# Attention fill schedule: group-1 keys of the A heads loaded one head earlier, vector-engine loop order rearranged, and the FFN norm root moved ahead of a weight conversion

A Trainium2 kernel in raw Bass, reviewed for correctness before it was run.

## The reference

~~~python
import jax, jax.numpy as jnp
from jax import lax
import numpy as np
D_MODEL = 1024
BATCH = 1
SEQ = 1024
DEPTH = 2
CHUNK = 64
HEAD_DIM = 64
A_HEADS = 8
A_KV_HEADS = 2
A_GROUP = A_HEADS // A_KV_HEADS
A_WINDOW = 128
A_LEFT_CHUNKS = A_WINDOW // CHUNK - 1
ROPE_THETA = 500000.0
ROT_DIM = HEAD_DIM // 4
B_HEADS = 8
B_LEFT_CHUNKS = 8
MAX_REL = 128
N_REL = 2 * MAX_REL + 1
A_Q = A_HEADS * HEAD_DIM
A_KV = A_KV_HEADS * HEAD_DIM
B_W = B_HEADS * HEAD_DIM
QKV_WIDTH = A_Q + 2 * A_KV + 3 * B_W
MIX_WIDTH = A_Q + B_W
QKV_SPLITS = (A_Q, A_Q + A_KV, A_Q + 2 * A_KV, A_Q + 2 * A_KV + B_W, A_Q + 2 * A_KV + 2 * B_W)
D_FF = 2816
CONV_W = 3
PLE_DIM = 256
EPS = 1e-6
NEG_INF = -1e30
kernel_name = "hybrid_swa_sink_chunk_relpos_convffn_ple"
def rmsnorm(x, g):
    xf = x.astype(jnp.float32)
    y = xf * lax.rsqrt(jnp.mean(xf * xf, axis=-1, keepdims=True) + EPS)
    return (y * g.astype(jnp.float32)).astype(x.dtype)
def partial_rope(x):
    s = x.shape[1]
    half = ROT_DIM // 2
    inv_freq = ROPE_THETA ** (-jnp.arange(half, dtype=jnp.float32) * (2.0 / ROT_DIM))
    ang = jnp.arange(s, dtype=jnp.float32)[:, None] * inv_freq[None, :]
    cos = jnp.cos(ang)[:, None, :]
    sin = jnp.sin(ang)[:, None, :]
    xr = x[..., :ROT_DIM].astype(jnp.float32)
    x1, x2 = xr[..., :half], xr[..., half:]
    rot = jnp.concatenate([x1 * cos - x2 * sin, x2 * cos + x1 * sin], axis=-1).astype(x.dtype)
    return jnp.concatenate([rot, x[..., ROT_DIM:]], axis=-1)
def chunk_band(t, n_left):
    b, s, h, d = t.shape
    nc = s // CHUNK
    tc = t.reshape(b, nc, CHUNK, h, d)
    tp = jnp.pad(tc, ((0, 0), (n_left, 0), (0, 0), (0, 0), (0, 0)))
    return jnp.concatenate([tp[:, j:j + nc] for j in range(n_left + 1)], axis=2)
def band_valid(nc, n_left):
    band_len = (n_left + 1) * CHUNK
    src_chunk = jnp.arange(nc)[:, None] - n_left + (jnp.arange(band_len) // CHUNK)[None, :]
    return src_chunk >= 0
def sliding_window_sink_attention(q, k, v, q_gain, k_gain, sinks):
    b, s = q.shape[:2]
    nc = s // CHUNK
    q = partial_rope(rmsnorm(q, q_gain))
    k = partial_rope(rmsnorm(k, k_gain))
    qc = q.reshape(b, nc, CHUNK, A_KV_HEADS, A_GROUP, HEAD_DIM)
    kb = chunk_band(k, A_LEFT_CHUNKS)
    vb = chunk_band(v, A_LEFT_CHUNKS)
    scores = jnp.einsum('bcqkgd,bclkd->bckgql', qc, kb).astype(jnp.float32) * (HEAD_DIM ** -0.5)
    valid = band_valid(nc, A_LEFT_CHUNKS)[None, :, None, None, None, :]
    scores = jnp.where(valid, scores, NEG_INF)
    sink = jnp.broadcast_to(sinks.astype(jnp.float32).reshape(1, 1, A_KV_HEADS, A_GROUP, 1, 1),
                            scores.shape[:-1] + (1,))
    probs = jax.nn.softmax(jnp.concatenate([scores, sink], axis=-1), axis=-1)[..., :-1]
    out = jnp.einsum('bckgql,bclkd->bcqkgd', probs.astype(v.dtype), vb)
    return out.reshape(b, s, A_HEADS * HEAD_DIM)
def chunked_relpos_attention(q, k, v, q_gain, k_gain, rel_table):
    b, s = q.shape[:2]
    nc = s // CHUNK
    band_len = (B_LEFT_CHUNKS + 1) * CHUNK
    q = rmsnorm(q, q_gain)
    k = rmsnorm(k, k_gain)
    qc = q.reshape(b, nc, CHUNK, B_HEADS, HEAD_DIM)
    kb = chunk_band(k, B_LEFT_CHUNKS)
    vb = chunk_band(v, B_LEFT_CHUNKS)
    scores = jnp.einsum('bcqhd,bclhd->bchql', qc, kb).astype(jnp.float32) * (HEAD_DIM ** -0.5)
    rel = (B_LEFT_CHUNKS * CHUNK + jnp.arange(CHUNK))[:, None] - jnp.arange(band_len)[None, :]
    idx = jnp.clip(rel, -MAX_REL, MAX_REL) + MAX_REL
    bias = jnp.transpose(rel_table[idx], (2, 0, 1)).astype(jnp.float32)
    scores = scores + bias[None, None]
    valid = band_valid(nc, B_LEFT_CHUNKS)[None, :, None, None, :]
    scores = jnp.where(valid, scores, NEG_INF)
    probs = jax.nn.softmax(scores, axis=-1)
    out = jnp.einsum('bchql,bclhd->bcqhd', probs.astype(v.dtype), vb)
    return out.reshape(b, s, B_HEADS * HEAD_DIM)
def conv_gated_mlp(x, w_up, conv_w, conv_b, w_down):
    s = x.shape[1]
    h = x @ w_up
    hp = jnp.pad(h, ((0, 0), (CONV_W - 1, 0), (0, 0)))
    hc = conv_b + hp[:, 0:s] * conv_w[0]
    for j in range(1, CONV_W):
        hc = hc + hp[:, j:j + s] * conv_w[j]
    a, g = jnp.split(hc, 2, axis=-1)
    return (jax.nn.silu(g) * a) @ w_down
def setup_inputs(seed: int = 0) -> dict:
    key = jax.random.key(seed)
    ks = jax.random.split(key, 20)
    f32 = jnp.float32
    nrm = lambda k, shape, scale: jax.random.normal(k, shape, f32) * scale
    gain = lambda k, shape: 1.0 + 0.02 * jax.random.normal(k, shape, f32)
    return {
        "x": nrm(ks[0], (BATCH, SEQ, D_MODEL), 1.0),
        "p": nrm(ks[1], (DEPTH, BATCH, SEQ, PLE_DIM), 1.0),
        "attn_norm": gain(ks[2], (DEPTH, D_MODEL)),
        "w_qkv": nrm(ks[3], (DEPTH, D_MODEL, QKV_WIDTH), D_MODEL ** -0.5),
        "a_q_norm": gain(ks[4], (DEPTH, HEAD_DIM)),
        "a_k_norm": gain(ks[5], (DEPTH, HEAD_DIM)),
        "a_sinks": nrm(ks[6], (DEPTH, A_HEADS), 0.5),
        "b_q_norm": gain(ks[7], (DEPTH, HEAD_DIM)),
        "b_k_norm": gain(ks[8], (DEPTH, HEAD_DIM)),
        "b_rel_bias": nrm(ks[9], (DEPTH, N_REL, B_HEADS), 0.5),
        "w_o": nrm(ks[10], (DEPTH, MIX_WIDTH, D_MODEL), MIX_WIDTH ** -0.5),
        "ffn_norm": gain(ks[11], (DEPTH, D_MODEL)),
        "w_up": nrm(ks[12], (DEPTH, D_MODEL, 2 * D_FF), D_MODEL ** -0.5),
        "conv_w": nrm(ks[13], (DEPTH, CONV_W, 2 * D_FF), CONV_W ** -0.5),
        "conv_b": nrm(ks[14], (DEPTH, 2 * D_FF), 0.02),
        "w_down": nrm(ks[15], (DEPTH, D_FF, D_MODEL), D_FF ** -0.5),
        "ple_norm": gain(ks[16], (DEPTH, D_MODEL)),
        "w_ple_gate": nrm(ks[17], (DEPTH, D_MODEL, D_MODEL), D_MODEL ** -0.5),
        "w_ple_proj": nrm(ks[18], (DEPTH, PLE_DIM, D_MODEL), PLE_DIM ** -0.5),
    }
def reference(x, p, attn_norm, w_qkv, a_q_norm, a_k_norm, a_sinks, b_q_norm, b_k_norm,
              b_rel_bias, w_o, ffn_norm, w_up, conv_w, conv_b, w_down, ple_norm,
              w_ple_gate, w_ple_proj):
    b, s, _ = x.shape
    h = x
    for i in range(DEPTH):
        hn = rmsnorm(h, attn_norm[i])
        qkv = hn @ w_qkv[i]
        aq, ak, av, bq, bk, bv, _rest = jnp.split(qkv, QKV_SPLITS + (QKV_WIDTH,), axis=-1)
        ya = sliding_window_sink_attention(
            aq.reshape(b, s, A_HEADS, HEAD_DIM),
            ak.reshape(b, s, A_KV_HEADS, HEAD_DIM),
            av.reshape(b, s, A_KV_HEADS, HEAD_DIM),
            a_q_norm[i], a_k_norm[i], a_sinks[i])
        yb = chunked_relpos_attention(
            bq.reshape(b, s, B_HEADS, HEAD_DIM),
            bk.reshape(b, s, B_HEADS, HEAD_DIM),
            bv.reshape(b, s, B_HEADS, HEAD_DIM),
            b_q_norm[i], b_k_norm[i], b_rel_bias[i])
        h = h + jnp.concatenate([ya, yb], axis=-1) @ w_o[i]
        h = h + conv_gated_mlp(rmsnorm(h, ffn_norm[i]), w_up[i], conv_w[i], conv_b[i], w_down[i])
        gate = jax.nn.sigmoid(rmsnorm(h, ple_norm[i]) @ w_ple_gate[i])
        h = h + (p[i] @ w_ple_proj[i]) * gate
    return h
_drawn_inputs = setup_inputs
def setup_inputs(seed=0):
    import zlib
    import numpy as np
    out = dict(_drawn_inputs(seed))
    spreads = {}
    factors = {'attn_norm': 8.0,
     'a_q_norm': 8.0,
     'a_k_norm': 8.0,
     'a_sinks': 8.0,
     'b_q_norm': 8.0,
     'b_k_norm': 8.0,
     'ffn_norm': 3.129,
     'conv_b': 3.12,
     'ple_norm': 47.288}
    for name, (base, spread) in spreads.items():
        noise = np.random.default_rng([zlib.crc32(name.encode()), seed]).standard_normal(out[name].shape)
        drawn = base * np.exp(spread * noise) if base else spread * noise
        out[name] = __import__('jax').numpy.asarray(drawn.astype(out[name].dtype))
    for name, factor in factors.items():
        out[name] = (out[name] * factor).astype(out[name].dtype)
    return out
~~~

## The kernel before

This version passed the check below.

Parts that the change does not touch are left out, as marked.

~~~python
import concourse.bass as bass
from concourse import mybir
from contextlib import ExitStack
DEPTH, SEQ, D_MODEL = 2, 1024, 1024
P = 128
TT = SEQ // P
KT = D_MODEL // P
HD = 64
A_HEADS, A_KV, B_HEADS = 8, 2, 8
A_GROUP = A_HEADS // A_KV
A_Q, A_K, A_V = 0, 512, 640
B_Q, B_K, B_V = 768, 1280, 1792
QKV = 2304
D_FF = 2816
FT = D_FF // P
PLE = 256
EPS = 1e-6
BIG = 1e30
HALF = 512
QC = 384
QCHUNKS = QKV // QC
QK_HEADS = (QCHUNKS - 1) * QC // HD
WIN_B = 640
WIN_A = 192
EXT = 768
SLOTS = QCHUNKS * 4 + 8 + (FT // 2) * 6 + 10
RAW_DMAS = 16 * (SLOTS // 2)
FFN_GROUPS = FT // 2
FFN_LOOP = (FFN_GROUPS - 1) // 2
B_ITEMS, A_ITEMS = B_HEADS * TT, A_HEADS * TT
ITEMS = B_ITEMS + A_ITEMS
PT_ACT, PT_DVE = B_ITEMS + A_ITEMS // 4, B_HEADS * 4 + A_ITEMS // 4
B_FILLS, A_FILLS = B_HEADS * 4, A_KV * 2 + A_HEADS * 2
# ... lines 34 to 38 left out
ROW = TT - 1
UPS, PAIRS, DOWNS = 4 * FFN_GROUPS, 2 * FFN_GROUPS, 2 * TT * FFN_GROUPS
CONSTS = 16 * 7
FILLS = B_FILLS + A_FILLS
XFILLS = 4 * KT
def window(kind, t):
    if kind == "B":
        return P * min(5, t + 1), 0
    return (WIN_A, HD) if t else (P, P)
def key_tiles(kind, t):
    if kind == "B":
        return [(j, max(0, t - 4) + j) for j in range(min(5, t + 1))]
    return [(0, t - 1), (1, t)] if t else [(1, 0)]
def fills(kind, head):
    new_keys = kind == "B" or head % A_GROUP == 0
    return [(x, half) for x in (("k", "q") if new_keys else ("q",)) for half in range(2)]
def fill_number(kind, head):
    return sum(len(fills(kind, x)) for x in range(head))
def fills_at(kind, head, t):
    return [f for f in range(len(fills(kind, head))) if t == (f if kind == "B" else f // 2 * 2)]
def kv(kind, head):
    return head % 2 if kind == "B" else head // A_GROUP % 2
def depth(kind):
    return (2, 1, 3, 2, 1, 1) if kind == "B" else (4, 4, 4, 4, 2, 2)
def trunk(nc, x, p_cols, w_qkv, w_o, w_up, w_down, w_gate, w_proj, norm_cols, conv_cols,
          a_gains, a_sinks, b_cols, bias_rows, ident_in, cos_in, sin_in, out):
    F, R = mybir.dt.float32, mybir.dt.float32r
    ALU, ACT, AX = mybir.AluOpType, mybir.ActivationFunctionType, mybir.AxisListType
    ds = bass.ds
    ctx = ExitStack()
    with ctx:
        def sb(name, shape, dt=F, stack=ctx):
            return stack.enter_context(nc.sbuf_tensor(name, shape, dt))
        def sem(name):
            return ctx.enter_context(nc.semaphore(name))
# ... lines 74 to 81 left out
        gains_a = sb("gains_a", [P, DEPTH * 2, HD])
        sinks = sb("sinks", [P, DEPTH * A_HEADS])
        qk_cols = sb("qk_cols", [P, DEPTH * 2 + 2])
        q_sum = sb("q_sum", [P, TT, QK_HEADS])
# ... lines 86 to 92 left out
        mask_a = sb("mask_a", [P, WIN_A])
        sink_g = sb("sink_g", [P, A_HEADS])
        neg_sink = sb("neg_sink", [P, A_HEADS])
        neg_max = sb("neg_max", [P, 2, TT])
        den = sb("den", [P, 2, TT])
# ... lines 98 to 106 left out
        probsT = sb("probsT", [P, 2, WIN_B])
        q_nat = sb("q_nat", [P, 2, TT, 2, HD])
        k_nat = sb("k_nat", [P, 2, TT, 2, HD])
        v_nat = sb("v_nat", [P, 2, TT, HD])
# ... lines 111 to 137 left out
        ps = ctx.enter_context(nc.psum_tensor("ps", [P, 8, HALF], F))
# ... lines 139 to 141 left out
        ext_rows = nc.dram_tensor("ext_rows", [DEPTH * B_HEADS, EXT], F).ap()
        toeplitz = bass.AP(tensor=ext_rows.tensor, offset=127,
                           ap=[[EXT, DEPTH * B_HEADS], [-1, HD], [1, WIN_B - HD]])
        skewed = nc.dram_tensor("bias_skewed", [DEPTH * B_HEADS, HD, WIN_B - HD], F).ap()
# ... lines 146 to 234 left out
        C_LOW, C_USED, C_COPIED, C_SUMS, C_HEADS, C_WO, C_CONV, C_ACT, C_DN, C_GATE, C_ROPE, C_FILL = 2, 2, 8, 2, 2, 8, 2, 2, 16, 2, 1, 8
# ... lines 236 to 239 left out
        def _(sp):
            sp.dma_start(ident[:, :], ident_in).then_inc(s_x_loaded, 16)
            sp.dma_start(h[:, :, :], x.rearrange("b (t p) d -> p (b t) d", p=P)).then_inc(s_x_loaded, 16)
            for dst, src in ((ncols, norm_cols), (ccols, conv_cols), (gains_a, a_gains), (sinks, a_sinks),
                             (cosb, cos_in), (sinb, sin_in)):
                sp.dma_start(dst[:], src).then_inc(s_consts_loaded, 16)
            sp.dma_start(qk_cols[:, 0:DEPTH * 2], b_cols).then_inc(s_consts_loaded, 16)
            with sp.Fori(0, DEPTH) as L:
                def load(slot, c, i, dst, src):
                    sp.wait_ge(s_w_low_ready, L * SLOTS + i * c + (slot + 1))
                    sp.dma_start(dst, src).then_inc(raw_loaded[slot % 2], 16)
                def rows2(slot, cols):
                    return w_raw[:, slot % 2, 0:2 * cols].rearrange("p (k n) -> p k n", k=2)
                def tiled(src):
                    return src.rearrange("a (k p) n -> p (a k) n", p=P)
                with sp.Fori(0, QCHUNKS) as i:
# ... lines 256 to 305 left out
        def _(pool):
# ... lines 307 to 317 left out
            with pool.Fori(0, DEPTH) as L:
                def low(slot, c=0, i=0):
                    pool.wait_ge(s_w_high_ready, L * SLOTS + i * c + (slot + 1))
                    nc.gpsimd.tensor_tensor(w_hl[:, slot % 2, 1, :], w_raw[:, slot % 2, :],
                                            w_hl[:, slot % 2, 0, :].bitcast(F), ALU.subtract) \
                        .then_inc(s_w_low_ready, 1)
                def norm_copy(dst, c0, head):
                    src = qkv[:, :, ds(c0, HD)].unsqueeze(2).to_broadcast([P, TT, 2, HD])
                    r = q_rstd[:, :, ds(head, 1)].unsqueeze(3).to_broadcast([P, TT, 2, HD])
                    return nc.gpsimd.tensor_tensor(dst, src, r, ALU.mult)
                def rotate(i, b):
                    nh, t = A_HEADS + A_KV, i * 2 + (b - 4)
                    v = qkv[:, ds(t, 1), 0:nh * HD].rearrange("p a (h d) -> p (a h) d", d=HD)
                    for h0, h1, kind in ((0, A_HEADS, 0), (A_HEADS, nh, 1)):
                        g = gains_a[:, ds(L * 2 + kind, 1), :].to_broadcast([P, h1 - h0, HD])
                        last = nc.gpsimd.tensor_tensor(v[:, h0:h1], v[:, h0:h1], g, ALU.mult)
# ... lines 334 to 363 left out
                settled(pool)
                with pool.Fori(0, B_HEADS // 2) as i:
                    for b in range(2):
                        pool.wait_ge(s_fill_ready, L * FILLS + i * 8 + (4 * b + C_FILL - 4))
                        settled(pool)
                        norm_copy(k_nat[:, b], i * 128 + (B_K + b * HD), i * 2 + (B_K // HD + b)) \
                            .then_inc(s_kn_ready, 1)
                        norm_copy(q_nat[:, b], i * 128 + (B_Q + b * HD), i * 2 + (B_Q // HD + b)) \
                            .then_inc(s_qn_ready, 1)
                        pool.wait_ge(s_head_done, L * 16 + i * 2 + (b + 1))
                        settled(pool)
                        nc.gpsimd.tensor_copy(v_nat[:, b], qkv[:, :, ds(i * 128 + (B_V + b * HD), HD)]) \
                            .then_inc(s_vn_ready, 1)
                for hd in range(A_HEADS):
                    g = hd // A_GROUP
                    before = B_FILLS + fill_number("A", hd - 1) if hd else B_FILLS - 4
                    pool.wait_ge(s_fill_ready, L * FILLS + (before + C_FILL))
                    if hd % A_GROUP == 0:
                        norm_copy(k_nat[:, g], A_K + g * HD, A_K // HD + g).then_inc(s_kn_ready, 1)
                    norm_copy(q_nat[:, hd % 2], hd * HD, hd).then_inc(s_qn_ready, 1)
                with pool.Fori(0, 2) as i:
                    for j in range(4):
                        low(O0 + j + 1, 4, i)
                for u in range(4):
                    low(U0 + u + 1)
                with pool.Fori(0, FFN_LOOP) as i:
                    for u in range(12):
                        low(FL0 + u + 1, 12, i)
                for slot in range(D10 + 1, SLOTS):
                    low(slot)
        @block.scalar
        def _(act):
# ... lines 396 to 401 left out
            with act.Fori(0, DEPTH) as L:
# ... lines 403 to 414 left out
                def table(function):
                    nc.scalar.activation(warm_out[:, :], warm_in[:, :], function)
                def norm_root(number):
                    act.wait_ge(s_mean_ready, L * 3 + (number + 1))
                    nc.scalar.activation(h_rms[:, :], h_mean[:, :], ACT.Sqrt).then_inc(s_rms_ready, 1)
                def x_high(first, gain):
                    for k in range(KT):
                        act.wait_ge(s_xfill, L * XFILLS + (first + k + 1))
                        settled(act)
                        scale = 1.0 if gain is None else ncols[:, ds(L * 3 * KT + (gain * KT + k), 1)]
# ... lines 425 to 431 left out
                norm_sums(0, range(TT // 2), 0, lambda t: None)
                norm_root(0)
                act.wait_ge(s_rstd_ready, L * 3 + 1)
                def qkv_bank(i, ic, t):
# ... lines 436 to 455 left out
                for t in range(TT):
                    qkv_bank(0, QCHUNKS - 1, t)
                    nc.scalar.activation(qkv[:, t, QKV - QC:], ps[:, t, 0:QC], ACT.Copy, scale=h_rstd[:, t:t + 1]) \
                        .then_inc(s_qkv_copied, 1)
                high(O0 + 1)
                table(ACT.Exp)
                def attend(kind, heads, i, ibase, ic, fbase, fc, first, last):
                    n_items = heads * TT
                    n_s, _, lead_s, lead_e, lead_t, span = depth(kind)
                    def within(first_item):
                        return [n for n in range(first_item, first_item + span) if n < n_items or not last]
                    def fill_high(hd, f, start=False):
                        x, half = fills(kind, hd)[f]
                        col0 = L * 2 if kind == "B" and not (last and hd == heads) else DEPTH * 2
                        act.wait_ge(s_fill_ready, L * FILLS + i * fc + (fbase + fill_number(kind, hd) + f + 1 + C_FILL))
                        settled(act)
                        dst = qs[:, hd % 2] if x == "q" else ks[:, kv(kind, hd), 0]
                        nc.scalar.activation(dst[:, half * HALF:(half + 1) * HALF], fill_bank(kind, hd, f, start), ACT.Copy,
                                             scale=qk_cols[:, ds(col0 + (x == "k"), 1)]) \
                            .then_inc(s_fill_high, 1)
                    def item(n):
                        return L * ITEMS + i * ic + (ibase + n + 1)
                    def exp(n):
                        t, hp = n % TT, n // TT % 2
                        keys, c0 = window(kind, t)
                        act.wait_ge(s_scores_biased, item(n))
                        if n >= n_s or not first:
                            act.wait_ge(s_pt_full, item(n - n_s))
                        nc.scalar.activation(buffer(probs, kind, n)[:, c0:c0 + keys],
# ... lines 485 to 487 left out
                    def copy_p(n):
                        if kind == "A" and n % 4 != 3:
                            return
                        act.wait_ge(s_pt_full, item(n))
                        if n >= n_s or not first:
                            act.wait_ge(s_pv_done, item(n - n_s))
                        if kind == "B":
                            w = min(window(kind, n % TT)[0], HALF)
                            dst, src = buffer(probsT, kind, n)[:, 0:w], ps[:, 4, 0:w]
                        else:
                            dst, src = pair_of(probsT, n), ps[:, pt_bank(kind, n), :]
                        nc.scalar.activation(dst, src, ACT.Copy) \
                            .then_inc(s_pt_act, 1)
                    if first and kind == "B":
                        for f in range(len(fills(kind, 0))):
                            fill_high(0, f, True)
                    if first:
                        for n in range(lead_e):
                            exp(n)
                        for n in range(lead_t):
                            copy_p(n)
                    for n in range(0, n_items, span):
                        t, hd = n % TT, n // TT
                        if hd + 1 < heads or kind == "B":
                            for f in fills_at(kind, hd + 1, t - span):
                                fill_high(hd + 1, f)
# ... lines 514 to 518 left out
                        if kind == "B":
                            for m in within(n + lead_t):
                                copy_p(m)
                        if kind == "A" and t == TT - 2:
                            act.wait_ge(s_den_part, L * A_HEADS + (hd + 1))
                            nc.scalar.activation(sink_e[:, hd % 2, :], sink_e[:, hd % 2, :], ACT.Exp) \
                                .then_inc(s_sink_exp, 1)
                attend("B", 2, 0, 0, 0, 0, 0, True, False)
                with act.Fori(0, B_HEADS // 2 - 2) as i:
                    attend("B", 2, i, 2 * TT, 2 * TT, 8, 8, False, False)
                attend("B", 2, 0, B_ITEMS - 2 * TT, 0, B_FILLS - 8, 0, False, True)
                attend("A", A_HEADS, 0, B_ITEMS, 0, B_FILLS, 0, True, True)
                x_high(KT, None)
                for j in range(7):
                    high(O0 + j + 2)
                table(ACT.Sqrt)
                norm_sums(1, range(TT), TT // 2, lambda t: act.wait_ge(s_wo_added, L * 2 * TT + (TT + t + 1 + C_WO)))
                high(U0 + 1)
                norm_root(1)
                x_high(2 * KT, 1)
                act.wait_ge(s_p_loaded, L * 16 + 16)
                for k in range(2):
                    nc.scalar.activation(pT[:, k, 0, :], pT_raw[:, k, :], ACT.Copy).then_inc(s_p_high, 1)
                def up_group(slot0, sc, ubase, uc, i, group, par):
                    def conv_first(u):
                        m = group * 2 + (u // 2 + u % 2 * FT)
                        act.wait_ge(s_w_used, L * SLOTS + i * sc + (slot0 + u + 1 + C_USED))
                        if u % 2 == 0:
                            act.wait_ge(s_act_ready, L * PAIRS + i * (uc // 2) + (ubase // 2 + u // 2 + 1))
                        settled(act)
                        nc.scalar.activation(hc_g[:, :] if u % 2 else hc_a[:, u // 2, :], pair(u % 2), ACT.Identity,
# ... lines 550 to 572 left out
                for n in range(2):
# ... lines 574 to 582 left out
                    if n == 0:
                        x_high(3 * KT, 2)
                        act.wait_ge(s_dn_added, L * DOWNS + DOWNS + C_DN)
                        norm_sums(2, range(TT // 2), TT // 2 + TT, lambda t: None)
                        norm_root(2)
                        act.wait_ge(s_rstd_ready, L * 3 + 3)
                    for j in (3, 4, 5):
# ... lines 590 to 602 left out
        def _(dve):
# ... lines 604 to 623 left out
            with dve.Fori(0, DEPTH) as L:
# ... lines 625 to 643 left out
                def norm_squares(number, base):
# ... lines 645 to 650 left out
                    dve.wait_ge(s_squares_v, L * TT + (base + TT // 2))
                def x_low(first, gain):
                    for k in range(KT):
                        dve.wait_ge(s_xhigh, L * XFILLS + (first + k + 1))
                        scale = 1.0 if gain is None else ncols[:, ds(L * 3 * KT + (gain * KT + k), 1)]
                        nc.vector.scalar_tensor_tensor(out=xT[:, k, 1, :], in0=pair(k), scalar=scale,
# ... lines 657 to 673 left out
                dve.wait_ge(s_w_used, L * SLOTS + O0 + C_USED)
                nc.vector.tensor_copy(sink_g[:, :], sinks[:, ds(L * A_HEADS, A_HEADS)])
                nc.vector.tensor_scalar(neg_sink[:, :], sinks[:, ds(L * A_HEADS, A_HEADS)], -1.0, None,
                                        ALU.mult).then_inc(s_sinks_set, 1)
                for b in range(2):
                    nc.vector.memset(bias[0:HD, b, WIN_B - HD:WIN_B], BIG)
                    last = nc.vector.memset(bias[HD:P, b, 0:HD], BIG)
                last.then_inc(s_att_set, 1)
                def attend(kind, heads, i, ibase, ic, fbase, fc, first, last):
                    n_items = heads * TT
                    n_s, _, lead_s, lead_e, lead_t, span = depth(kind)
                    def within(first_item):
                        return [n for n in range(first_item, first_item + span) if n < n_items or not last]
                    def fill_low(hd, f, start=False):
                        x, half = fills(kind, hd)[f]
                        col0 = L * 2 if kind == "B" and not (last and hd == heads) else DEPTH * 2
                        dve.wait_ge(s_fill_high, L * FILLS + i * fc + (fbase + fill_number(kind, hd) + f + 1))
                        rows = slice(half * HALF, (half + 1) * HALF)
                        if x == "q":
                            dst = top = qs[HD:P, hd % 2, rows]
                            src, col = fill_bank(kind, hd, f, start)[HD:P], qk_cols[HD:P, ds(col0, 1)]
                        else:
                            dst, top = ks[:, kv(kind, hd), 1, rows], ks[:, kv(kind, hd), 0, rows]
                            src, col = fill_bank(kind, hd, f, start), qk_cols[:, ds(col0 + 1, 1)]
                        nc.vector.scalar_tensor_tensor(out=dst, in0=src, scalar=col, in1=top.bitcast(F),
                                                       op0=ALU.mult, op1=ALU.subtract).then_inc(s_fill_low, 1)
                    def item(n):
                        return L * ITEMS + i * ic + (ibase + n + 1)
                    def add_bias(n):
                        t, hd = n % TT, n // TT
                        keys, c0 = window(kind, t)
                        if kind == "B" and t == 0:
                            dve.wait_ge(bias_loaded[hd % 2],
                                        L * (B_HEADS * 16) + i * 32 + (ibase // (2 * TT) + hd // 2 + 1) * 32)
                        dve.wait_ge(s_scores_ready, item(n if kind == "B" else n // 2 * 2 + 1))
                        if n >= n_s or not first:
                            dve.wait_ge(s_p_ready, item(n - n_s))
                        settled(dve)
# ... lines 712 to 718 left out
                    def copy_p(n):
                        keys = window(kind, n % TT)[0]
                        if kind == "B" and keys <= HALF or kind == "A" and n % 4 != 1:
                            return
                        dve.wait_ge(s_pt_full, item(n))
                        if n >= n_s or not first:
                            dve.wait_ge(s_pv_done, item(n - n_s))
                        if kind == "B":
                            dst, src = buffer(probsT, kind, n)[:, HALF:WIN_B], ps[:, 5, 0:P]
                        else:
                            c = 0 if n % TT > 1 else P
                            dst, src = pair_of(probsT, n)[:, c:], ps[:, pt_bank(kind, n), c:]
                        nc.vector.tensor_copy(dst, src).then_inc(s_pt_dve, 1)
                    def den_count(hd, step):
                        if kind == "B":
                            return L * (B_HEADS + 2 * A_HEADS) + i * 2 + (ibase // TT + hd + 1)
                        return L * (B_HEADS + 2 * A_HEADS) + (B_HEADS + 2 * hd + step)
                    def finish(hd):
                        hp = hd % 2
                        dve.wait_ge(s_pv_done, item(hd * TT + TT - 1))
                        if kind == "A":
                            dve.wait_ge(s_sink_exp, L * A_HEADS + (hd + 1))
                            nc.vector.tensor_tensor(den[:, hp, :], den[:, hp, :], sink_e[:, hp, :], ALU.add) \
                                .then_inc(s_den_ready, 1)
# ... lines 743 to 746 left out
                        nc.vector.tensor_tensor(
                            qkv[:, :, ds(i * (2 * HD) + (q0 + hd * HD), HD)],
                            ps[:, 6 + hp, :].rearrange("p (t d) -> p t d", d=HD),
                            rden[:, :].unsqueeze(2).to_broadcast([P, TT, HD]), ALU.mult) \
                            .then_inc(s_head_done, 1)
                    if first and kind == "B":
                        for f in range(len(fills(kind, 0))):
                            fill_low(0, f, True)
                    if first:
                        for n in range(lead_s):
                            add_bias(n)
                        for n in range(lead_t):
                            copy_p(n)
                    for n in range(0, n_items, span):
                        t, hd = n % TT, n // TT
                        if t == 0 and (hd or not first):
                            finish(hd - 1)
                        late = kind == "A" and len(fills(kind, hd + 1)) == 4
                        if not late:
                            for m in within(n + lead_s):
                                add_bias(m)
                        if hd + 1 < heads or kind == "B":
                            for f in fills_at(kind, hd + 1, t - span):
                                fill_low(hd + 1, f)
                        if late:
                            for m in within(n + lead_s):
                                add_bias(m)
                        for m in within(n + lead_t):
                            copy_p(m)
                        if kind == "A" and t == 4:
                            dve.wait_ge(s_scores_biased, item(hd * TT + TT - 1))
                            nc.vector.tensor_scalar(sink_e[:, hd % 2, :], neg_max[:, hd % 2, :], sink_g[:, hd:hd + 1],
                                                    None, ALU.add).then_inc(s_den_part, 1)
                    if last:
                        finish(heads - 1)
                attend("B", 2, 0, 0, 0, 0, 0, True, False)
                with dve.Fori(0, B_HEADS // 2 - 2) as i:
                    attend("B", 2, i, 2 * TT, 2 * TT, 8, 8, False, False)
                attend("B", 2, 0, B_ITEMS - 2 * TT, 0, B_FILLS - 8, 0, False, True)
                dve.wait_ge(s_sinks_set, L + 1)
                dve.wait_ge(s_pt_full, L * ITEMS + B_ITEMS)
                for n in range(4):
                    last_set = nc.vector.memset(buffer(probs, "A", n)[:, 0:HD], 0.0)
                last_set.then_inc(s_probs_zeroed, 1)
                attend("A", A_HEADS, 0, B_ITEMS, 0, B_FILLS, 0, True, True)
                x_low(KT, None)
                with dve.Fori(0, 2) as i:
# ... lines 794 to 811 left out
                def conv(ubase, uc, i, group, u):
                    m = group * 2 + (u // 2 + u % 2 * FT)
                    dst = hc_g[:, :] if u % 2 else hc_a[:, u // 2, :]
                    number = L * UPS + i * uc + (ubase + u + 1)
                    dve.wait_ge(s_conv_first, number)
                    nc.vector.scalar_tensor_tensor(
                        out=dst[:, 1:], in0=pair(u % 2)[:, :SEQ - 1], scalar=ccols[:, ds(L * (8 * FT) + m + 2 * FT, 1)],
                        in1=dst[:, 1:], op0=ALU.mult, op1=ALU.add).then_inc(s_conv_mid, 1)
                    dve.wait_ge(s_conv_mid, number)
                    nc.vector.scalar_tensor_tensor(
                        out=dst[:, 2:], in0=pair(u % 2)[:, :SEQ - 2], scalar=ccols[:, ds(L * (8 * FT) + m, 1)],
                        in1=dst[:, 2:], op0=ALU.mult, op1=ALU.add).then_inc(s_conv_done, 1)
                def gate(ubase, uc, i, e):
                    dve.wait_ge(s_silu_done, L * PAIRS + i * (uc // 2) + (ubase // 2 + e + 1))
# ... lines 826 to 875 left out
        def _(pe):
# ... lines 877 to 880 left out
            with pe.Fori(0, DEPTH) as L:
                def slot_ready(slot, c=0, i=0):
                    pe.wait_ge(s_w_low_ready, L * SLOTS + i * c + (slot + 1 + C_LOW))
                def transpose_x(first, source, free=None, ready=None):
                    if ready is not None:
                        for t in range(TT):
                            ready(t)
# ... lines 888 to 891 left out
                    for k in range(0 if ready is None else 4, KT):
                        if k < 4 and free is not None:
                            free(k)
                        if k >= 4:
                            pe.wait_ge(s_xlow, L * XFILLS + (first + k - 4 + 1))
                        for t in range(TT):
                            last = nc.tensor.transpose(pair(k)[:, t * P:(t + 1) * P], source(t, k), ident[:, :])
                        last.then_inc(s_xfill, 1)
                def products(dst, lhs, t, k, w, kk, n, first, last):
                    cols = slice(t * P, (t + 1) * P)
                    wh, wl = (w[:, x, kk * n:(kk + 1) * n] for x in range(2))
                    nc.tensor.matmul(dst, lhs[:, k, 0, cols], wh, start=first, stop=False)
                    nc.tensor.matmul(dst, lhs[:, k, 0, cols], wl, start=False, stop=False)
                    return nc.tensor.matmul(dst, lhs[:, k, 1, cols], wh, start=False, stop=last)
                def row_chunk(slot0, c, i, n, bank_free, full, first=None):
                    for j in range(4):
                        slot_ready(slot0 + j, c, i)
                        for t in range(TT):
                            if j == 0:
                                bank_free(t)
                                if first is not None and t % 2 == 0:
                                    pe.wait_ge(s_xlow, L * XFILLS + (first + KT // 2 + t // 2 + 1))
                            for kk in range(2):
                                mm = products(ps[:, t, 0:n], xT, t, 2 * j + kk, w_hl[:, (slot0 + j) % 2], kk, n,
                                              j == 0 and kk == 0, j == 3 and kk == 1)
                            if j == 3 and t < ROW:
                                mm.then_inc(full, 1)
                        mm.then_inc(s_w_used, 1)
                pe.wait_ge(s_gate_added, L * 2 * TT + C_GATE)
                transpose_x(0, lambda t, k: h[:, t, k * P:(k + 1) * P])
                with pe.Fori(0, QCHUNKS) as i:
                    row_chunk(0, 4, i, QC,
                              lambda t: pe.wait_ge(s_qkv_copied, L * QCHUNKS * TT + i * TT + (t + 1)), s_qkv_full, 0)
                pe.wait_ge(s_qkv_copied, L * QCHUNKS * TT + QCHUNKS * TT + C_COPIED)
                settled(pe)
                def attend(kind, heads, i, ibase, ic, fbase, fc, first, last):
                    n_items = heads * TT
                    n_s, n_t, lead_s, _, lead_t, span = depth(kind)
                    def within(first_item):
                        return [n for n in range(first_item, first_item + span) if n < n_items or not last]
                    def fill(hd, f, start=False):
                        x, half = fills(kind, hd)[f]
                        number = L * FILLS + i * fc + (fbase + fill_number(kind, hd) + f)
                        if not start and kind == "B" and f == 0:
                            pe.wait_ge(s_head_done, L * 16 + i * 2 + (ibase // TT + hd + 1))
                        elif not start:
                            pe.wait_ge(s_fill_low, number - (kind == "A"))
                        if x == "q":
                            if half == 0:
                                pe.wait_ge(s_qn_ready, L * 16 + i * 2 + (ibase // TT + hd + 1))
                            src = q_nat[:, hd % 2]
                        else:
                            if half == 0 and kind == "B":
                                pe.wait_ge(s_kn_ready, L * 10 + i * 2 + (ibase // TT + hd + 1))
                            elif half == 0:
                                pe.wait_ge(s_kn_ready, L * 10 + (B_HEADS + hd // A_GROUP + 1))
                            src = k_nat[:, kv(kind, hd)]
                        for t in range(4):
                            done = nc.tensor.transpose(fill_bank(kind, hd, f, start)[:, t * P:(t + 1) * P],
                                                       src[:, 4 * half + t].rearrange("p a d -> p (a d)"), ident[:, :])
                        done.then_inc(s_fill_ready, 1)
                    def item(n):
                        return L * ITEMS + i * ic + (ibase + n + 1)
                    def score(n):
                        t, hd = n % TT, n // TT
                        if t == 0:
                            pe.wait_ge(s_fill_low, L * FILLS + i * fc + (fbase + fill_number(kind, hd + 1)))
                        if kind == "B" and (n >= n_s or not first):
                            pe.wait_ge(s_scores_biased, item(n - n_s))
                        if kind == "A" and n % 2 == 0 and n >= n_s:
                            pe.wait_ge(s_scores_biased, item(n + 1 - n_s))
                        keys, _ = window(kind, t)
                        k0 = (t + 1) * P - keys
                        for c in range(0, keys, HALF):
                            w = min(HALF, keys - c)
                            for part in range(2):
                                done = nc.tensor.matmul(score_bank(kind, n)[:, c:c + w],
                                                        qs[:, hd % 2, t * P:(t + 1) * P],
                                                        ks[:, kv(kind, hd), part, k0 + c:k0 + c + w],
                                                        start=part == 0, stop=part == 1)
                        done.then_inc(s_scores_ready, 1)
                    def copied(n):
                        if kind == "A":
                            if n // 2 % 2:
                                pe.wait_ge(s_pt_act, L * PT_ACT + (B_ITEMS + n // 4 + 1))
                            else:
                                pe.wait_ge(s_pt_dve, L * PT_DVE + (B_HEADS * 4 + n // 4 + 1))
                            return
                        pe.wait_ge(s_pt_act, L * PT_ACT + i * ic + (ibase + n + 1))
# ... lines 981 to 983 left out
                    def transpose_p(n):
                        pe.wait_ge(s_p_ready, item(n))
                        if n >= n_t or not first:
                            copied(n - n_t)
                        for j, _ in key_tiles(kind, n % TT):
# ... lines 989 to 992 left out
                    def values(n):
                        t, hd = n % TT, n // TT
                        copied(n)
                        if kind == "B" and t == 0:
                            pe.wait_ge(s_vn_ready, L * B_HEADS + i * 2 + (ibase // TT + hd + 1))
                        elif t == 0:
                            pe.wait_ge(s_head_done, L * 16 + (B_HEADS + hd + 1))
                        tiles = key_tiles(kind, t)
                        for j, kt in tiles:
                            if kind == "B":
                                v = v_nat[:, kv(kind, hd), kt, :]
                            else:
                                v = qkv[:, kt, A_V + hd // A_GROUP * HD:A_V + (hd // A_GROUP + 1) * HD]
                            done = nc.tensor.matmul(ps[:, 6 + hd % 2, t * HD:(t + 1) * HD],
                                                    buffer(probsT, kind, n)[:, j * P:(j + 1) * P], v,
                                                    start=j == tiles[0][0], stop=j == tiles[-1][0])
                        done.then_inc(s_pv_done, 1)
                    if first and kind == "B":
                        for f in range(len(fills(kind, 0))):
                            fill(0, f, True)
                    if first:
# ... lines 1014 to 1044 left out
                transpose_x(2 * KT, lambda t, k: hs[:, t, k * P:(k + 1) * P],
                            ready=lambda t: pe.wait_ge(s_hs_ready, L * TT + t + 1))
                def up(slot0, sc, ubase, uc, i, first=False):
                    for u in range(4):
                        slot = slot0 + u
# ... lines 1050 to 1104 left out
def kernel(x, p, attn_norm, w_qkv, a_q_norm, a_k_norm, a_sinks, b_q_norm, b_k_norm, b_rel_bias, w_o,
# ... lines 1106 to 1135 left out
    args = [nc.dram_tensor(k, v.shape, mybir.dt.from_np(v.dtype), kind="ExternalInput").ap()
            for k, v in arrays.items()]
    args.append(nc.dram_tensor("out_0", (1, SEQ, D_MODEL), mybir.dt.float32, kind="ExternalOutput").ap())
# ... lines 1139 to 1142 left out
~~~

## The change

The change moves two of the A-head operand fills one head earlier. The second KV group's keys are transposed with head 3's queries, so head 4 no longer needs four fills before its first score. Because a head then waits only for its own two query fills, the vector engine can always do A scores before A fills and finish the previous head afterwards, while in B the fills go first. The square root of the second norm is also issued before the next weight conversion, so that the reciprocal and the scaled activations can start sooner.

~~~diff
--- before.py
+++ after.py
@@ -49,10 +49,12 @@
     if kind == "B":
         return [(j, max(0, t - 4) + j) for j in range(min(5, t + 1))]
     return [(0, t - 1), (1, t)] if t else [(1, 0)]
 def fills(kind, head):
-    new_keys = kind == "B" or head % A_GROUP == 0
-    return [(x, half) for x in (("k", "q") if new_keys else ("q",)) for half in range(2)]
+    q, k = ([(x, half, b) for half in range(2)] for x, b in (("q", head % 2), ("k", kv(kind, head + (kind == "A")))))
+    if kind == "B" or head == 0:
+        return [("k", half, kv(kind, head)) for half in range(2)] + q
+    return q + k if (head + 1) % A_GROUP == 0 and head + 1 < A_HEADS else q
 def fill_number(kind, head):
     return sum(len(fills(kind, x)) for x in range(head))
 def fills_at(kind, head, t):
     return [f for f in range(len(fills(kind, head))) if t == (f if kind == "B" else f // 2 * 2)]
@@ -374,14 +376,15 @@
                         settled(pool)
                         nc.gpsimd.tensor_copy(v_nat[:, b], qkv[:, :, ds(i * 128 + (B_V + b * HD), HD)]) \
                             .then_inc(s_vn_ready, 1)
                 for hd in range(A_HEADS):
-                    g = hd // A_GROUP
                     before = B_FILLS + fill_number("A", hd - 1) if hd else B_FILLS - 4
                     pool.wait_ge(s_fill_ready, L * FILLS + (before + C_FILL))
-                    if hd % A_GROUP == 0:
-                        norm_copy(k_nat[:, g], A_K + g * HD, A_K // HD + g).then_inc(s_kn_ready, 1)
-                    norm_copy(q_nat[:, hd % 2], hd * HD, hd).then_inc(s_qn_ready, 1)
+                    for x, half, b in fills("A", hd):
+                        if half == 0 and x == "k":
+                            norm_copy(k_nat[:, b], A_K + b * HD, A_K // HD + b).then_inc(s_kn_ready, 1)
+                        elif half == 0:
+                            norm_copy(q_nat[:, b], hd * HD, hd).then_inc(s_qn_ready, 1)
                 with pool.Fori(0, 2) as i:
                     for j in range(4):
                         low(O0 + j + 1, 4, i)
                 for u in range(4):
@@ -464,13 +467,13 @@
                     n_s, _, lead_s, lead_e, lead_t, span = depth(kind)
                     def within(first_item):
                         return [n for n in range(first_item, first_item + span) if n < n_items or not last]
                     def fill_high(hd, f, start=False):
-                        x, half = fills(kind, hd)[f]
+                        x, half, b = fills(kind, hd)[f]
                         col0 = L * 2 if kind == "B" and not (last and hd == heads) else DEPTH * 2
                         act.wait_ge(s_fill_ready, L * FILLS + i * fc + (fbase + fill_number(kind, hd) + f + 1 + C_FILL))
                         settled(act)
-                        dst = qs[:, hd % 2] if x == "q" else ks[:, kv(kind, hd), 0]
+                        dst = qs[:, b] if x == "q" else ks[:, b, 0]
                         nc.scalar.activation(dst[:, half * HALF:(half + 1) * HALF], fill_bank(kind, hd, f, start), ACT.Copy,
                                              scale=qk_cols[:, ds(col0 + (x == "k"), 1)]) \
                             .then_inc(s_fill_high, 1)
                     def item(n):
@@ -532,10 +535,10 @@
                 for j in range(7):
                     high(O0 + j + 2)
                 table(ACT.Sqrt)
                 norm_sums(1, range(TT), TT // 2, lambda t: act.wait_ge(s_wo_added, L * 2 * TT + (TT + t + 1 + C_WO)))
+                norm_root(1)
                 high(U0 + 1)
-                norm_root(1)
                 x_high(2 * KT, 1)
                 act.wait_ge(s_p_loaded, L * 16 + 16)
                 for k in range(2):
                     nc.scalar.activation(pT[:, k, 0, :], pT_raw[:, k, :], ACT.Copy).then_inc(s_p_high, 1)
@@ -684,17 +687,17 @@
                     n_s, _, lead_s, lead_e, lead_t, span = depth(kind)
                     def within(first_item):
                         return [n for n in range(first_item, first_item + span) if n < n_items or not last]
                     def fill_low(hd, f, start=False):
-                        x, half = fills(kind, hd)[f]
+                        x, half, b = fills(kind, hd)[f]
                         col0 = L * 2 if kind == "B" and not (last and hd == heads) else DEPTH * 2
                         dve.wait_ge(s_fill_high, L * FILLS + i * fc + (fbase + fill_number(kind, hd) + f + 1))
                         rows = slice(half * HALF, (half + 1) * HALF)
                         if x == "q":
-                            dst = top = qs[HD:P, hd % 2, rows]
+                            dst = top = qs[HD:P, b, rows]
                             src, col = fill_bank(kind, hd, f, start)[HD:P], qk_cols[HD:P, ds(col0, 1)]
                         else:
-                            dst, top = ks[:, kv(kind, hd), 1, rows], ks[:, kv(kind, hd), 0, rows]
+                            dst, top = ks[:, b, 1, rows], ks[:, b, 0, rows]
                             src, col = fill_bank(kind, hd, f, start), qk_cols[:, ds(col0 + 1, 1)]
                         nc.vector.scalar_tensor_tensor(out=dst, in0=src, scalar=col, in1=top.bitcast(F),
                                                        op0=ALU.mult, op1=ALU.subtract).then_inc(s_fill_low, 1)
                     def item(n):
@@ -758,22 +761,23 @@
                         for n in range(lead_t):
                             copy_p(n)
                     for n in range(0, n_items, span):
                         t, hd = n % TT, n // TT
-                        if t == 0 and (hd or not first):
+                        if kind == "B" and t == 0 and (hd or not first):
                             finish(hd - 1)
-                        late = kind == "A" and len(fills(kind, hd + 1)) == 4
-                        if not late:
+                        if kind == "A":
                             for m in within(n + lead_s):
                                 add_bias(m)
                         if hd + 1 < heads or kind == "B":
                             for f in fills_at(kind, hd + 1, t - span):
                                 fill_low(hd + 1, f)
-                        if late:
+                        if kind == "B":
                             for m in within(n + lead_s):
                                 add_bias(m)
                         for m in within(n + lead_t):
                             copy_p(m)
+                        if kind == "A" and t == 0 and hd:
+                            finish(hd - 1)
                         if kind == "A" and t == 4:
                             dve.wait_ge(s_scores_biased, item(hd * TT + TT - 1))
                             nc.vector.tensor_scalar(sink_e[:, hd % 2, :], neg_max[:, hd % 2, :], sink_g[:, hd:hd + 1],
                                                     None, ALU.add).then_inc(s_den_part, 1)
@@ -929,24 +933,24 @@
                     n_s, n_t, lead_s, _, lead_t, span = depth(kind)
                     def within(first_item):
                         return [n for n in range(first_item, first_item + span) if n < n_items or not last]
                     def fill(hd, f, start=False):
-                        x, half = fills(kind, hd)[f]
+                        x, half, b = fills(kind, hd)[f]
                         number = L * FILLS + i * fc + (fbase + fill_number(kind, hd) + f)
                         if not start and kind == "B" and f == 0:
                             pe.wait_ge(s_head_done, L * 16 + i * 2 + (ibase // TT + hd + 1))
                         elif not start:
                             pe.wait_ge(s_fill_low, number - (kind == "A"))
                         if x == "q":
                             if half == 0:
                                 pe.wait_ge(s_qn_ready, L * 16 + i * 2 + (ibase // TT + hd + 1))
-                            src = q_nat[:, hd % 2]
+                            src = q_nat[:, b]
                         else:
                             if half == 0 and kind == "B":
                                 pe.wait_ge(s_kn_ready, L * 10 + i * 2 + (ibase // TT + hd + 1))
                             elif half == 0:
-                                pe.wait_ge(s_kn_ready, L * 10 + (B_HEADS + hd // A_GROUP + 1))
-                            src = k_nat[:, kv(kind, hd)]
+                                pe.wait_ge(s_kn_ready, L * 10 + (B_HEADS + b + 1))
+                            src = k_nat[:, b]
                         for t in range(4):
                             done = nc.tensor.transpose(fill_bank(kind, hd, f, start)[:, t * P:(t + 1) * P],
                                                        src[:, 4 * half + t].rearrange("p a d -> p (a d)"), ident[:, :])
                         done.then_inc(s_fill_ready, 1)
@@ -954,9 +958,10 @@
                         return L * ITEMS + i * ic + (ibase + n + 1)
                     def score(n):
                         t, hd = n % TT, n // TT
                         if t == 0:
-                            pe.wait_ge(s_fill_low, L * FILLS + i * fc + (fbase + fill_number(kind, hd + 1)))
+                            own = 4 if kind == "B" or hd == 0 else 2
+                            pe.wait_ge(s_fill_low, L * FILLS + i * fc + (fbase + fill_number(kind, hd) + own))
                         if kind == "B" and (n >= n_s or not first):
                             pe.wait_ge(s_scores_biased, item(n - n_s))
                         if kind == "A" and n % 2 == 0 and n >= n_s:
                             pe.wait_ge(s_scores_biased, item(n + 1 - n_s))
~~~

## The check

The check is the build for the chip, then a run in the instruction-level simulator with its race detector on. The run must end, and the outputs must be finite and agree with the reference within bounds. The ways it can end:

A. it passes
B. a data race: two accesses to the same memory (SBUF, PSUM or DRAM) that nothing orders, a PSUM bank conflict among them
C. a semaphore race: a wait that different increments can meet, or an increment or clear that is not ordered with a wait and can change what the wait sees
D. deadlock or hang: instructions wait on each other for ever, whether the build finds the cycle, the simulator stops, or the run times out
E. NaN or inf turns up in an output or on the way
F. wrong values: finite, but they differ from the reference by more than the check allows
G. a read of memory that was never written or still holds another tile's data, or an access out of bounds
H. the build refuses the kernel: no space, an operand or instruction that the hardware rules do not allow, or a check of the builder such as low-precision accumulation
I. the chip stops the program with an error

## The review, before the run

**Fill lists and counts.** For A, `fills` now gives 4, 2, 2, 4, 2, 2, 2, 2 entries. That is 20, equal to `A_FILLS`, so the `L * FILLS` bases stay right in both layers. `fill_number("A", ·)` is 0, 4, 6, 8, 12, 14, 16, 18. A head 0 is filled by the last B attend as `fills("B", 2)`, which gives buffer 0 for k and q, as `score` expects. Each unpacking site shown takes three values.

**Pool sources.** `s_fill_ready` carries a credit of 8.
- Head 3 waits for 32+6 real fills, so all B fills and A heads 0 and 1 are done. It may then write `q_nat[:, 1]` and `k_nat[:, 1]`, the latter last read by B head 7.
- Head 4 waits for 32+8, which covers head 2, the last reader of `q_nat[:, 0]`.
- Head 5 waits for 32+12, which covers head 3.
- `s_kn_ready` still gets ten increments per layer. PE's `B_HEADS + b + 1` is 9 for group 0 and 10 for group 1.

**`ks` and `qs`.** `ks[:, 1]` is now rewritten while head 2 runs. A heads 0 to 3 read `ks[:, 0]`. The last reader of `ks[:, 1]` was B head 7, ordered by PE program order and then `s_fill_ready`. The `qs` parity is unchanged.

**Score wait.** Head 3 waits for 8+2 fills, its queries only, and uses the old keys. Head 4 waits for 12+2, which includes fills 10 and 11, the new keys. No head can read unfilled keys.

**Fill banks in A.** `s_fill_low, number - (kind == "A")` implies two alternating banks. Every A list has even length, so index parity equals `f` parity and the rotation holds.

**Deadlock in A.** The risky trip is the loop over head 2.
- At t=2 PE issues fills 10 and 11, which need nine and ten finished `fill_low`. DVE supplies those at t=2, after `add_bias` of items 6 and 7.
- This works if PE issues the scores before the fills in a trip. That loop is not shown, but the old B code forces this order for B. There DVE did `add_bias(n+3)` before `fill_low(f-1)`, and PE's fill `f` waits for that `fill_low`. Fills ahead of scores would have hung the version that passed.
- At t=4 PE's first score of head 3 needs only ten `fill_low`. DVE can therefore run `add_bias` before fills 10 and 11. This is why `late` can go.

**Deadlock in B.** `fill_low` now precedes `add_bias`. At trip n it needs ACT's `fill_high` of trip n, which comes first in ACT's trip, and PE's fill of trip n-1. ACT's trip n-1 needs biased scores n+1 (DVE trip n-2) and `s_pt_full` for n (PE trip n-1). PE's trip n-1 needs bias n (DVE trip n-3), copies of n-1 (DVE trip n-2) and the previous `fill_low` (DVE trip n-1). Nothing reaches forward to DVE trip n.

**`finish` moved in A.**
- `finish(hd-1)` still runs in the t=0 trip. PE's `values` for head hd+1 needs it one head later, so its PV bank is still protected by `s_head_done`.
- ACT's writes to `den` for head hd+1, which has the same parity, wait for `add_bias` at t=4, after `finish`.
- `add_bias` at t=0 writes the other parity of `neg_max` and keeps its own `s_p_ready` wait.
- DVE's `copy_p` does nothing at t=0, because items n+2 and n+3 are not 1 mod 4.
- The order of `s_den_ready` increments is unchanged.

**`norm_root(1)` before `high(U0 + 1)`.** The mean needs the `wo_added` tiles and ACT's own square sums. WO needs slots up to O0+7, and the preceding loop converts through O0+8. Pool's next step, `low(U0 + 1)`, waits for the later conversion, but nothing in the mean path waits for it. The count order of `s_w_high_ready` is the same.

**PSUM.** The PSUM page of the Trainium skill says that two engines on one bank and quadrant collide even when both read. ACT and DVE reads of a fill bank remain serial through `s_fill_high`, and PE's rewrite through `s_fill_low`.

**Numerics.** The arithmetic is the same.

The least trusted place is PE's unshown attend loop. If A there issued fills before scores, head 2 at t=2 would hang.

A 0.86, B 0.03, C 0.01, D 0.06, E 0.005, F 0.015, G 0.005, H 0.01, I 0.005

Forecast: A.

## The result

The version passed the check.

## Which parts matter

Each of these was run through the same check:

- the change without its part at lines 53 to 383 (from `new_keys = kind == "B" or head % A_GROUP == 0`) of the kernel before: was refused by the build ("ValueError: not enough values to unpack (expected 3, got 2) /   line 394, in trunk: @block.scalar /   line 526, in _: attend("B", 2, 0, 0, 0, 0, 0, True, False)")
- the change without its part at lines 468 to 472 (from `x, half = fills(kind, hd)[f]`) of the kernel before: was refused by the build ("ValueError: too many values to unpack (expected 2) /   line 397, in trunk: @block.scalar /   line 529, in _: attend("B", 2, 0, 0, 0, 0, 0, True, False)")
- the change without its part at lines 942 to 958 (from `src = q_nat[:, hd % 2]`) of the kernel before: deadlocked ("DeadlockException: Deadlock detected! / simulate(): machine quiescent with 6 timeline(s) still parked — deadlock: /   core 0 I-10715: parked on SemWait { wait: SyncWait { sync_type: semaphore, id: 109, ant_name: Some("w_low_ready"), wait_mode: sem_ge_reg, wait_value: None, wait_reg: Some("SP_tmp_229") }, receive_overhead_ns: 0 }")

## Why

The change holds because the fill order, the score wait and the vector engine's order agree with each other. One run with a part left out deadlocked, and the code shows there a score wait that no longer agrees with the vector engine's order.

**Score wait against DVE order, head 3 of A.** `fills` returns 4, 2, 2, 4, 2, 2, 2, 2 entries for the A heads.
- Head 3's own queries are A fills 8 and 9. The new keys for head 4 are fills 10 and 11, placed after them by `return q + k`.
- With `own = 4 if kind == "B" or hd == 0 else 2`, head 3's first score (item 24) waits for 8 + 2 = 10 A lows.
- On DVE, with `fills_at(kind, hd + 1, t - span)` and span 2, fills 8 and 9 are lowered at t=2 of head 2. Fills 10 and 11 are lowered at t=4.
- In that t=4 trip (n = 20), `add_bias` of items 24 and 25 now comes first. It waits for `item(25)` of `s_scores_ready`. Ten lows are already given, so this wait does not hold PE back.

**The run without lines 942 to 958** put back `fill_number(kind, hd + 1)` in `score`, which is 12 for head 3, and it deadlocked. In code order on DVE, `add_bias(24)` stands before `fill_low(3, 2)` and `fill_low(3, 3)`. On PE, the wait stands before the matmuls of item 24.
- DVE waits for PE's scores.
- PE waits for the eleventh and twelfth lows, which only DVE gives, and only after that `add_bias`.

This cycle needs none of the lines left out. The printed parked instruction is SP's wait on `w_low_ready`. That fits a downstream stall, because Pool reaches its later `low` calls only after the A head loop. The message does not name the cycle itself. The same run also put back the source `k_nat[:, kv(kind, hd)]` and the smaller `s_kn_ready` count. A smaller count cannot park PE, so the count above points at the score wait.

**Key buffers.** `kv(kind, head + (kind == "A"))` gives 1 for head 3, so the early keys go to `ks[:, 1]` while heads 0 to 3 read `ks[:, 0]`. Writing `kv(kind, head)` there would write to `ks[:, 0]`, which heads 2 and 3 still read, and leave `ks[:, 1]` without the new keys (not run). Writing `k + q` would let the two-fill wait cover the keys and leave the queries unordered (not run).

**Pool sources.** Head 3 waits for 32 + 6 real fills before it writes `q_nat[:, 1]` and `k_nat[:, 1]`. Their last readers are A head 1 and B head 7, both inside that count. PE's `B_HEADS + b + 1` asks for 10 before it transposes the new keys.

**`finish` moved in A.** It still runs in the t=0 trip. The next head's `add_bias` of the same `den` parity comes at t=4, after it.

**B order.** `fill_low` before `add_bias` follows ACT's own trip order, where `fill_high` stands at the top. The passing run shows no hang or race.

**`norm_root(1)` earlier.** It waits only on the mean. The order of `high` calls among themselves is unchanged.

**What is not settled.** The other two runs were refused by the build over the length of the tuples, "expected 3, got 2" and "expected 2". They show only that `fills` and its callers must change together. The DVE reordering and the moved `norm_root`, each left out alone, were not run. PE's trip order in A and the bank rule of `fill_bank` are in lines left out, and only the pass speaks for them.

## On a chip

The PSUM page of the Trainium skill says that two engines on one bank and quadrant at the same time raise an error on the chip, even when both only read. As far as the code is printed, it orders PE, ACT and DVE on the fill banks through `s_fill_ready`, `s_fill_high` and `s_fill_low`, with `s_head_done` for the first fill of a head issued in B, but no chip run is shown. Whether the new order is any faster is also not shown.

## The review in hindsight

The forecast was right. The deciding step was "At t=4 PE's first score of head 3 needs only ten `fill_low`. DVE can therefore run `add_bias` before fills 10 and 11." The run with the old score wait put back deadlocked, which is what that count predicts when ten becomes twelve.

The review kept a chance of deadlock for PE's unshown A loop, since PE's fill 10 needs nine lows and DVE gives the ninth only after `add_bias` in the same trip. It supported the scores-first order from the old B code, said plainly that this was for B, and named the place as the least trusted. The pass closes that doubt.

One point rests on less than its wording suggests. In "index parity equals `f` parity and the rotation holds", the parity follows from even list lengths, but the rotation follows only if `fill_bank` picks the bank by that parity, and its body is not printed. The pass does not contradict it.

## What to carry to other kernels

When work for a later stage is pulled earlier, recount every wait that used "all fills so far". A wait that still includes the early work can close a cycle with an engine that does this work after the waiter's result, as the code shows for the old score wait, whose run deadlocked. A wait that is lowered must in turn be checked against everything that the waiter reads. Count the increments given at that exact trip against the number waited for, in each engine's program order. The engine named in a deadlock message may only be downstream, so start the search for the cycle from the waits that changed.
